# A change to a kernel

A Trainium2 kernel in raw Bass. Each change is traced through the code before it is run; then its result is given, and at the end why.

## The inputs

From the reference program:

~~~python
D_MODEL = 1024
BATCH = 1
SEQ = 1024
DEPTH = 1
DEC_BATCH = 8
DEC_SEQ = 16
PAST_LEN = 128
CHUNK = 64
W_A = 512
CONV_A_WIDTH = 3
N_HEADS = 4
HEAD_K = 128
HEAD_V = 128
W_QK = N_HEADS * HEAD_K
W_VV = N_HEADS * HEAD_V
W_QKV = 2 * W_QK + W_VV
CONV_QKV_WIDTH = 4
D_FF = 4 * D_MODEL
IN_SIZES = (W_A, W_A, W_A, W_QKV, W_VV, N_HEADS, N_HEADS, D_MODEL, D_MODEL)
IN_WIDTH = 3 * W_A + W_QKV + W_VV + 2 * N_HEADS + 2 * D_MODEL
EPS = 1e-6
kernel_name = "hybrid_stream_gconv_gdn_step"
_drawn_inputs = setup_inputs
def setup_inputs(seed: int = 0) -> dict:
    key = jax.random.key(seed)
    ks = jax.random.split(key, 24)
    f32 = jnp.float32
    nrm = lambda k, s, sc: jax.random.normal(k, s, f32) * sc
    dt = jnp.exp(jax.random.uniform(ks[10], (DEPTH, N_HEADS), f32, np.log(1e-3), np.log(1e-1)))
    return {
        "x_prompt": nrm(ks[0], (BATCH, SEQ, D_MODEL), 1.0),
        "x_sample": nrm(ks[1], (DEC_BATCH, DEC_SEQ, D_MODEL), 1.0),
        "state_conv_a": nrm(ks[2], (DEPTH, DEC_BATCH, CONV_A_WIDTH - 1, W_A), 1.0),
        "state_conv_qkv": nrm(ks[3], (DEPTH, DEC_BATCH, CONV_QKV_WIDTH - 1, W_QKV), 1.0),
        "state_delta": nrm(ks[4], (DEPTH, DEC_BATCH, N_HEADS, HEAD_K, HEAD_V), HEAD_K ** -0.5),
        "norm1_g": 1.0 + nrm(ks[5], (DEPTH, D_MODEL), 0.02),
        "w_in": nrm(ks[6], (DEPTH, D_MODEL, IN_WIDTH), D_MODEL ** -0.5),
        "conv_a_w": nrm(ks[7], (DEPTH, CONV_A_WIDTH, W_A), CONV_A_WIDTH ** -0.5),
        "w_a_out": nrm(ks[8], (DEPTH, W_A, D_MODEL), W_A ** -0.5),
        "conv_qkv_w": nrm(ks[9], (DEPTH, CONV_QKV_WIDTH, W_QKV), CONV_QKV_WIDTH ** -0.5),
        "a_log": jnp.log(jax.random.uniform(ks[11], (DEPTH, N_HEADS), f32, 1.0, 16.0)),
        "dt_bias": dt + jnp.log(-jnp.expm1(-dt)),
        "onorm_g": 1.0 + nrm(ks[12], (DEPTH, HEAD_V), 0.02),
        "w_b_out": nrm(ks[13], (DEPTH, W_VV, D_MODEL), W_VV ** -0.5),
        "w_o": nrm(ks[14], (DEPTH, D_MODEL, D_MODEL), D_MODEL ** -0.5),
        "norm2_g": 1.0 + nrm(ks[15], (DEPTH, D_MODEL), 0.02),
        "w_up": nrm(ks[16], (DEPTH, D_MODEL, D_FF), D_MODEL ** -0.5),
        "w_down": nrm(ks[17], (DEPTH, D_FF, D_MODEL), D_FF ** -0.5),
        "final_g": 1.0 + nrm(ks[18], (D_MODEL,), 0.02),
    }
def setup_inputs(seed=0):
    import zlib
    import numpy as np
    out = dict(_drawn_inputs(seed))
    spreads = {}
    factors = {'onorm_g': 8.0, 'norm2_g': 3.423, 'final_g': 2.896}
    for name, (base, spread) in spreads.items():
        noise = np.random.default_rng([zlib.crc32(name.encode()), seed]).standard_normal(out[name].shape)
        drawn = base * np.exp(spread * noise) if base else spread * noise
        out[name] = __import__('jax').numpy.asarray(drawn.astype(out[name].dtype))
    for name, factor in factors.items():
        out[name] = (out[name] * factor).astype(out[name].dtype)
    return out
~~~

## The kernel

This version passes the check below. Parts that the changes do not touch are left out, as marked.

~~~python
from contextlib import ExitStack
import numpy as np
import concourse.bass as bass
from concourse import mybir
ACT = mybir.ActivationFunctionType
ALU = mybir.AluOpType
F32 = mybir.dt.float32
F32R = mybir.dt.float32r
P = 128
D = 1024
KD = D // P
ROWS_P, STREAMS, SLEN = 1024, 8, 16
# ... lines 13 to 15 left out
NW = ROWS // NT
WA = 512
TA = WA // P
H = 4
WQKV = 1536
# ... lines 21 to 83 left out
        ps = stack.enter_context(nc.psum_tensor("ps", [P, 8, 512], F32))
# ... lines 85 to 112 left out
class Builder:
    def __init__(self, nc, stack, ps, at, mem, con, vec, ba, stat, half, hist_q, hist_a, xn_hi, xn_lo,
                 rows, qkv, ident, ones):
        self.nc, self.stack, self.ps, self.at, self.mem = nc, stack, ps, at, mem
# ... lines 117 to 120 left out
    def sems(self, *names):
        self.n_sems += 1
        made = [self.nc.alloc_semaphore(name=f"{n}_{self.n_sems}") for n in names]
# ... lines 124 to 140 left out
    def front(self, table, norm1_g, norm2_g, conv_qkv_w, conv_a_w, onorm_g, state_conv_qkv, state_conv_a,
              x_prompt, x_sample, w_in, a_log, dt_bias):
        nc, ps, stat = self.nc, self.ps, self.stat
        L, S0 = padded(4)
        A = L - 3
# ... lines 146 to 168 left out
        squared, mean, rooted, scaled_ok, turned, n_hi, n_lo = self.sems(
# ... lines 170 to 179 left out
        self.z_out = z_out = self.sems(*(f"z_out{f}" for f in range(H)))
# ... lines 181 to 185 left out
        bank = lambda f, g: nth[f, g] % 4
# ... lines 187 to 196 left out
        with nc.Block() as block:
            @block.sync
            def _(sp):
# ... lines 200 to 235 left out
                for f in range(H):
                    sp.wait_ge(z_evac, NT * (f + 1))
                    sp.dma_start(self.z_store[f], z_sb[f % 2]).then_inc(z_out[f], 16)
            @block.scalar
            def _(act):
# ... lines 241 to 246 left out
                def rounded(r):
                    act.wait_ge(turned, r + 1)
# ... lines 249 to 346 left out
            def _(pool):
# ... lines 348 to 351 left out
                for r in range(RT):
                    pool.wait_ge(mean, r + 1)
                    nc.gpsimd.tensor_tensor(stat[:, 2, r:r + 1], stat[:, 1, r:r + 1], self.half[:, 0:1],
                                            ALU.pow).then_inc(rooted, 1)
            @block.vector
            def _(dve):
# ... lines 358 to 361 left out
                def scale(r):
                    if r == 0:
                        dve.wait_ge(gain_in, 16)
                    if r >= 2:
                        dve.wait_ge(turned, r - 1)
                    dve.wait_ge(rooted, r + 1)
# ... lines 368 to 472 left out
                for f in range(H):
                    if f + 2 < H:
                        rest(TQ + f + 2)
                    if f >= 2:
                        dve.wait_ge(z_out[f - 2], 16)
# ... lines 478 to 482 left out
            def _(pe):
                def turn(r):
# ... lines 485 to 490 left out
                    last.then_inc(turned, 1)
# ... lines 492 to 543 left out
                for tile in range(2, TZ):
# ... lines 545 to 552 left out
                    if tile == 7:
                        pe.wait_ge(gate_dve, 20)
                        mm, con = nc.tensor.matmul, self.con
# ... lines 556 to 588 left out
    def delta(self, state_delta, p_delta, s_delta, conv_prompt, conv_sample):
# ... lines 590 to 595 left out
        for n in range(2):
            b = {k: small(f"{k}{n}", H, P) for k in ("dec", "ft", "egb", "kt", "vp", "pt", "ti", "tt")}
            b["qkg"] = small(f"qkg{n}", 2, H, P)
            b["qg"], b["kg"] = b["qkg"][:, 0, :, :], b["qkg"][:, 1, :, :]
            b["ww"], b["on"] = b["ti"], b["vp"]
# ... lines 601 to 603 left out
        state, sd, junk = small("state", H, P), small("sd", H, P), small("junk", H, P)
        lanes[0]["yy"], lanes[1]["yy"] = small("yy0", H, P), small("yy1", H + 1, P // 2)
        assert t[0] <= self.mem.h + RT * D * 4 - 4864
        self.delta_lanes(self.gates, self.egls, s_all, state, sd, junk, lanes, state_delta, p_delta, s_delta,
                         conv_prompt, conv_sample)
    def delta_lanes(self, v, egls, s_all, state, sd, junk, lanes, state_delta, p_delta, s_delta,
                    conv_prompt, conv_sample):
        nc, ps, con, qkv = self.nc, self.ps, self.con, self.qkv
        SAMPLE = RT - 1
        gain = self.vec[:, V_ON:V_ON + 1]
        signals = ("ngc", "sg", "gb", "kk", "pq", "ktr", "vtr", "dif", "dec", "egb", "kks", "fm", "ft", "pt", "kt", "vp",
                   "kg", "qg", "x", "yy", "t0", "tr", "tt", "tt6", "p", "ti", "fin", "tl", "ks", "rr", "u", "ww", "o", "s",
                   "sq", "osq", "f", "on", "otr", "oout", "ksq", "kn", "sigma", "k4", "vr", "qtr", "qsq", "qn")
        sem = [dict(zip(signals, self.sems(*(f"{s}{n}_done" for s in signals)))) for n in range(2)]
        tails_turned, tails_out, tails_stored, yy_cleared = self.sems("tails_turned", "tails_out", "tails_stored", "yy_cleared")
        M_TAIL = 3 * (1 + STREAMS)
        tails = self.at("state_rows", [M_TAIL, WQKV], F32, self.mem.t + 2 * 10 * 2048)
        state_done, sd_done, s_in, sv_made, sv_kept, wx_done, s_halves, s_decayed, s_out, stored = self.sems(
            "state_done", "sd_done", "s_in", "sv_made", "sv_kept", "wx_done", "s_halves", "s_decayed", "s_out", "stored")
        SV_BANKS, CHANGE_BANKS = (2, 7), (4, 6, 0, 2)
        HP, TOP = P // 2, LEVELS - 1
        bank = lambda n: ps[:, n, :].rearrange("p (h c) -> p h c", c=P)
# ... lines 626 to 629 left out
        part = lambda which, n: qkv[:, which * H:(which + 1) * H, n * P:(n + 1) * P]
# ... lines 631 to 633 left out
        per_row = lambda name, n: v[name][:, n, :, None].to_broadcast([P, H, P])
        table = lambda col, n: con[:, None, col + kind(n) * P:col + (kind(n) + 1) * P].to_broadcast([P, H, P])
        whole = lambda l: con[:, None, C_LEV + (l > 0) * P:C_LEV + ((l > 0) + 1) * P].to_broadcast([P, H, P])
        level = lambda l: con[:, None, C_HALF + (l - 1) * HP:C_HALF + l * HP].to_broadcast([P, H, HP])
# ... lines 638 to 643 stand in the diff
            @block.sync
            def _(sp):
                sp.wait_ge(tails_out, 1)
                sp.dma_start(conv_prompt.rearrange("l b t c -> (l b t) c"), tails[0:3, :]).then_inc(tails_stored, 16)
                sp.dma_start(conv_sample.rearrange("l s t c -> (l s t) c"), tails[3:M_TAIL, :]).then_inc(tails_stored, 16)
# ... lines 649 to 651 left out
                sp.wait_ge(state_done, RT - 1)
                sp.dma_start(p_delta[0, 0].rearrange("h k v -> k h v"), state[:, :, :]).then_inc(stored, 16)
# ... lines 654 to 656 left out
                sp.wait_ge(stored, 16 * (H + 1))
                for f in range(H):
                    sp.wait_ge(self.z_out[f], 16)
# ... lines 660 to 684 stand in the diff
                        mul(s_all[:, h, :, :], s_all[:, h, :, :], egls[:, :, h:h + 1].to_broadcast([P, STREAMS, P])
                            ).then_inc(s_decayed, 1)
                def rooted(n):
                    b, s, c, _ = of(n)
# ... lines 689 to 709 stand in the diff
                copy = nc.scalar.copy
                def exps(n):
                    b, s, c, z = of(n)
                    act.wait_ge(s["dif"], c + 1)
                    nc.scalar.activation(b["dec"][:, :, :], b["dec"][:, :, :], ACT.Exp).then_inc(s["dec"], 1)
                def grown(n):
                    b, s, c, z = of(n)
                    if c:
                        act.wait_ge(s["kg"], c)
                        act.wait_ge(s["qg"], c)
                    nc.scalar.activation(b["egb"][:, :, :], bank(z + 2), ACT.Exp).then_inc(s["egb"], 1)
                def turned(n):
                    b, s, c, z = of(n)
                    act.wait_ge(s["tr"], c + 1)
                    copy(b["tt"][:, :, :], bank(z + 2)).then_inc(s["tt6"], 1)
                def taken(n, l):
                    b, s, c, z = of(n)
                    if l < last_level(n):
                        act.wait_ge(s["p"], 5 * c + l)
                        copy(even(b["ti"], l), blocks(bank(z + 1)[:, :, 0:HP], l)).then_inc(s["ti"], 1)
# ... lines 730 to 736 stand in the diff
                    for h in range(H):
                        nc.scalar.activation(junk[:, h, :], bank(z + 1)[:, h, :], ACT.Square,
                                             accum_out=v["osum"][:, n, h:h + 1]).then_inc(s["sq"], 1)
                def key_squares(n):
                    b, s, c, z = of(n)
# ... lines 742 to 761 stand in the diff
                def keys(n):
                    b, s, c, z = of(n)
                    if c:
# ... lines 765 to 774 left out
                def back(n):
                    b, s, c, z = of(n)
                    act.wait_ge(s["otr"], c + 1)
                    nc.scalar.activation(part(0, n), bank(z + 3), ACT.Copy, scale=gain).then_inc(s["oout"], 1)
                def stream_products(x):
                    act.wait_ge(sv_made, x + 1)
                    copy(qkv[:, 2 * H:2 * H + 2, 2 * x * P:2 * (x + 1) * P],
                         ps[:, SV_BANKS[x], :].rearrange("p (w c) -> p w c", w=2)).then_inc(sv_kept, 1)
                key_squares(0)
# ... lines 784 to 820 stand in the diff
                back(SAMPLE - 1)
                back(SAMPLE)
            @block.vector
            def _(dve):
                tensor = nc.vector.tensor_tensor
                def differences(n):
                    b, s, c, z = of(n)
                    dve.wait_ge(s["ngc"], c + 1)
                    dve.wait_ge(s["gb"], c + 1)
                    tensor(b["dec"][:, :, :], bank(z + 2), b["dec"][:, :, :], ALU.add).then_inc(s["dif"], 1)
                def scaled_keys(n):
                    b, s, c, z = of(n)
                    dve.wait_ge(s["sg"], c + 1)
                    dve.wait_ge(s["kk"], c + 1)
                    tensor(b["ft"][:, :, :], bank(z), b["ft"][:, :, :], ALU.mult).then_inc(s["kks"], 1)
                def decayed(n):
                    b, s, c, z = of(n)
                    dve.wait_ge(s["dec"], c + 1)
                    dve.wait_ge(s["kks"], c + 1)
                    tensor(b["ft"][:, :, :], b["ft"][:, :, :], b["dec"][:, :, :], ALU.mult).then_inc(s["fm"], 1)
                def factors(n):
                    b, s, c, z = of(n)
                    dve.wait_ge(s["fm"], c + 1)
                    tensor(b["ft"][:, :, :], idb, b["ft"][:, :, :], ALU.subtract).then_inc(s["ft"], 1)
                def queries(n):
                    b, s, c, z = of(n)
                    dve.wait_ge(s["pq"], c + 1)
                    tensor(b["pt"][:, :, :], bank(z + 1), b["dec"][:, :, :], ALU.mult).then_inc(s["pt"], 1)
                def key_norms(n):
                    b, s, c, z = of(n)
                    dve.wait_ge(s["ksq"], H * (c + 1))
# ... lines 852 to 859 left out
                def values(n):
                    b, s, c, z = of(n)
                    dve.wait_ge(s["vr"], c + 1)
                    dve.wait_ge(s["vtr"], c + 1)
                    tensor(b["vp"][:, :, :], bank(z + 3), per_row("vr", n), ALU.mult).then_inc(s["vp"], 1)
# ... lines 865 to 870 stand in the diff
                def turned(n, l):
                    b, s, c, z = of(n)
                    if l <= last_level(n):
                        dve.wait_ge(s["ti"], 5 * c + l - 1)
                        nc.vector.transpose(flat(b["tt"]), flat(b["ti"])).then_inc(s["tt"], 1)
                def masked(n, l):
                    b, s, c, z = of(n)
                    if l <= last_level(n):
                        dve.wait_ge(s["x"], TOP * c + l)
                        if n == SAMPLE and l == last_level(n):
                            tensor(b["yy"][:, :, :], bank(z), whole(l), ALU.mult).then_inc(s["yy"], 1)
                        else:
                            tensor(blocks(packed(b["yy"]), l), even(bank(z), l), blocks(level(l), l), ALU.mult).then_inc(s["yy"], 1)
                def solved(n):
                    b, s, c, z = of(n)
                    dve.wait_ge(s["fin"], c + 1)
                    if n == SAMPLE:
                        nc.vector.tensor_copy(b["tt"][:, :, :], bank(z + 1)).then_inc(s["tl"], 1)
                    else:
                        nc.vector.tensor_copy(b["tt"][0:HP, :, HP:P], bank(z + 1)[0:HP, :, HP:P]).then_inc(s["tl"], 1)
                def rest(n):
                    b, s, c, z = of(n)
                    dve.wait_ge(s["ks"], (n + 1) // 2 if n % 2 else n // 2)
# ... lines 894 to 896 left out
                def weighted(n):
                    b, s, c, z = of(n)
                    dve.wait_ge(s["u"], c + 1)
                    tensor(b["ww"][:, :, :], bank(z), per_row("sigma", n), ALU.mult).then_inc(s["ww"], 1)
                def carry(n):
                    b, s, c, z = of(n)
                    dve.wait_ge(s["s"], c + 1)
                    if n:
                        dve.wait_ge(sd_done, n)
                        tensor(state[:, :, :], bank(z + 2), sd[:, :, :], ALU.add).then_inc(state_done, 1)
                    else:
                        nc.vector.tensor_copy(state[:, :, :], bank(z + 2)).then_inc(state_done, 1)
                def mean(n):
                    b, s, c, z = of(n)
                    dve.wait_ge(s["qsq"], H * (c + 1))
                    nc.vector.tensor_scalar(v["q_eps"][:, n, :], v["qsum"][:, n, :], 4 * EPS, P * EPS, ALU.add, ALU.mult
                                            ).then_inc(s["qn"], 1)
                    dve.wait_ge(s["sq"], H * (c + 1))
# ... lines 915 to 917 left out
                def spread(h):
                    ww = lanes[SAMPLE % 2]["ww"]
                    tensor(qkv[:, H + h, 0:STREAMS * P].rearrange("p (s c) -> p s c", c=P),
                           ww[:, h, None, :].to_broadcast([P, STREAMS, P]),
                           con[:, C_SEQ:C_SEL, None].to_broadcast([P, STREAMS, P]), ALU.mult).then_inc(wx_done, 1)
# ... lines 923 to 927 left out
                        tensor(s_all[:, h, 4 * x:4 * x + 4, :], s_all[:, h, 4 * x:4 * x + 4, :], bank(CHANGE_BANKS[j % 4]),
                               ALU.add).then_inc(s_out, 1)
# ... lines 930 to 982 stand in the diff
                mean(SAMPLE - 1)
                dve.wait_ge(sem[SAMPLE % 2]["ww"], SAMPLE // 2 + 1)
                dve.wait_ge(sem[1]["kg"], SAMPLE // 2)
                spread(0)
                spread(1)
                mean(SAMPLE)
                spread(2)
                spread(3)
# ... lines 991 to 993 left out
            def _(pe):
                mm, turn = nc.tensor.matmul, nc.tensor.transpose
                def spread(n):
                    b, s, c, z = of(n)
                    if n >= 2:
                        pe.wait_ge(state_done, n - 1)
                    for h in range(H):
                        last = turn(bank(z + 2)[:, h, :], v["gc"][:, n, h:h + 1].to_broadcast([P, P]), self.ident)
                    last.then_inc(s["gb"], 1)
                def key_products(n):
                    b, s, c, z = of(n)
                    for h in range(H):
                        last = mm(bank(z)[:, h, :], part(1, n)[:, h, :], part(1, n)[:, h, :], start=True, stop=True)
                    last.then_inc(s["kk"], 1)
                def query_products(n):
                    b, s, c, z = of(n)
                    if c:
                        pe.wait_ge(s["on"], H * c)
                    for h in range(H):
                        last = mm(bank(z + 1)[:, h, :], part(1, n)[:, h, :], part(0, n)[:, h, :], start=True, stop=True)
                    last.then_inc(s["pq"], 1)
                def turn_keys(n):
                    b, s, c, z = of(n)
                    if n == 2:
                        pe.wait_ge(s["qsq"], H)
                    elif c:
                        pe.wait_ge(s["rr"], c if n % 2 else c - 1)
                    for h in range(H):
                        last = turn(bank(z + 3)[:, h, :], part(1, n)[:, h, :], self.ident)
                    last.then_inc(s["ktr"], 1)
                def turn_values(n):
                    b, s, c, z = of(n)
                    if c:
                        pe.wait_ge(s["oout"], c)
                    else:
                        pe.wait_ge(s["ksq"], H)
                        pe.wait_ge(s["kt"], H)
                    for h in range(H):
                        last = turn(bank(z + 3)[:, h, :], part(2, n)[:, h, :], self.ident)
                    last.then_inc(s["vtr"], 1)
                def turn_queries(n):
                    b, s, c, z = of(n)
                    pe.wait_ge(s["vp"], c + 1)
                    for h in range(H):
                        last = turn(bank(z + 3)[:, h, :], part(0, n)[:, h, :], self.ident)
                    last.then_inc(s["qtr"], 1)
                def level_begin(n, l):
                    b, s, c, z = of(n)
                    if l > last_level(n):
                        return
                    if l == 1:
# ... lines 1045 to 1057 stand in the diff
                        return
                    if l == 1:
                        pe.wait_ge(s["pt"], c + 1)
                    if l == TOP:
                        pe.wait_ge(s["tt6"], c + 1)
                    else:
                        pe.wait_ge(s["tt"], 5 * c + l)
                    pe.wait_ge(s["yy"], 6 * c + l)
                    if l < last_level(n):
                        if l == 1 and c == 0:
                            pe.wait_ge(yy_cleared, 2)
                        for h in range(H):
                            last = mm(bank(z + 1)[:, h, :], b["tt"][:, h, :], flat(b["yy"])[:, h * HP:h * HP + P],
                                      start=True, stop=True)
                        last.then_inc(s["p"], 1)
                    elif n == SAMPLE:
                        for h in range(H):
                            last = mm(bank(z + 1)[:, h, :], b["yy"][:, h, :], b["tt"][:, h, :], start=True, stop=True)
                        last.then_inc(s["fin"], 1)
                    else:
                        for h in range(H):
                            last = mm(bank(z + 1)[:, h, :], flat(b["yy"])[:, h * HP:h * HP + P], b["tt"][:, h, :],
                                      start=True, stop=True)
                        last.then_inc(s["fin"], 1)
                def state_rows(n):
                    b, s, c, z = of(n)
                    pe.wait_ge(s["kg"], c + 1)
                    pe.wait_ge(s["qsq"], H * (c + 1))
                    pe.wait_ge(state_done, n)
                    for h in range(H):
                        last = mm(bank(z + 3)[:, h, :], b["kg"][:, h, :], state[:, h, :], start=True, stop=True)
                    last.then_inc(s["ks"], 1)
                def stream_products(x):
                    b, s, c, z = of(SAMPLE)
                    if x == 0:
                        pe.wait_ge(s["kg"], c + 1)
                        pe.wait_ge(s["qg"], c + 1)
                        pe.wait_ge(s_in, 16 * H)
                    else:
                        pe.wait_ge(sem[1]["rr"], SAMPLE // 2)
                    out = ps[:, SV_BANKS[x], :].rearrange("p (w h c) -> p w h c", w=2, h=2)
                    for h in range(2):
                        for r in range(STREAMS):
                            rows = slice(r * SLEN, (r + 1) * SLEN)
                            last = mm(out[:, :, h, rows], s_all[:, 2 * x + h, r, :], b["qkg"][:, :, 2 * x + h, rows],
                                      start=True, stop=True)
                    last.then_inc(sv_made, 1)
                def stream_key_rows():
# ... lines 1106 to 1109 left out
                    last.then_inc(s["ks"], 1)
                def stream_query_rows():
                    b, s, c, z = of(SAMPLE)
                    for h in range(H):
                        mm(bank(z + 1)[:, h, :], sv(0, h), self.ident, start=(h == 0), stop=False)
                def solve(n):
                    b, s, c, z = of(n)
                    pe.wait_ge(s["tl"], c + 1)
                    if n:
                        pe.wait_ge(s["rr"], (n + 1) // 2 if n % 2 else n // 2)
                    for h in range(H):
                        last = mm(bank(z)[:, h, :], b["tt"][:, h, :], b["vp"][:, h, :], start=True, stop=True)
                    last.then_inc(s["u"], 1)
                def state_part(n):
# ... lines 1124 to 1126 left out
                    pe.wait_ge(s["qg"], c + 1)
                    for h in range(H):
                        mm(bank(z + 1)[:, h, :], b["qg"][:, h, :], state[:, h, :], start=(h == 0), stop=False)
                def output(n):
                    b, s, c, z = of(n)
                    pe.wait_ge(s["ww"], c + 1)
                    for h in range(H):
                        last = mm(bank(z + 1)[:, h, :], b["pt"][:, h, :], b["ww"][:, h, :], start=(n == 0),
                                  stop=(n == 0 or h == H - 1))
                    last.then_inc(s["o"], 1)
# ... lines 1137 to 1142 stand in the diff
                def new_streams(h):
                    b, s, c, z = of(SAMPLE)
                    pe.wait_ge(wx_done, h + 1)
                    if h == 0:
                        pe.wait_ge(state_done, SAMPLE)
                        pe.wait_ge(s["kt"], H * (c + 1))
                    for x in range(2):
# ... lines 1150 to 1152 left out
                        mm(ps[:, CHANGE_BANKS[j % 4], :], b["kt"][:, h, :], qkv[:, H + h, x * 512:(x + 1) * 512],
                           start=True, stop=True).then_inc(s_halves, 1)
                def turn_output(n):
                    b, s, c, z = of(n)
                    pe.wait_ge(s["on"], H * (c + 1))
                    if valid(n + 2):
                        pe.wait_ge(s["ksq"], H * (c + 2))
                        pe.wait_ge(s["kt"], H * (c + 2))
                    for h in range(H):
                        last = turn(bank(z + 3)[:, h, :], b["on"][:, h, :], self.ident)
                    last.then_inc(s["otr"], 1)
# ... lines 1164 to 1225 stand in the diff
                output(SAMPLE)
                new_streams(0)
                turn_output(SAMPLE - 1)
# ... lines 1229 to 1232 left out
    def middle(self, w_in, w_b_out, w_a_out, a_prompt, a_sample):
        nc, ps = self.nc, self.ps
        L, S0 = padded(3)
        A = L - 2
# ... lines 1237 to 1253 left out
        for col, first in ((COL_GB, True), (0, None), (COL_GA, False)):
            if first is None:
                UNITS += [(kind, f) for f in range(TA) for kind in ("C", "X", "B")]
            else:
                for i in range(KD // 2):
                    UNITS += [("gb" if first else "ga", 2 * i), ("gb" if first else "ga", 2 * i + 1),
                              ("yb" if first else "ya", i)]
# ... lines 1261 to 1263 left out
        for u, (kind, m) in enumerate(UNITS):
            tiles = (2 * m, 2 * m + 1) if kind in ("yb", "ya") else (m,)
            THIRDS += [(u, tile, g) for tile in tiles for g in range(NT)]
            if (kind, m) == ("ga", 0):
                THIRDS.append((u, "tails", 0))
        nth = {x: n for n, x in enumerate(THIRDS)}
        last_third = {u: n for n, (u, tile, _) in enumerate(THIRDS) if tile != "tails"}
        by_act = lambda n: UNITS[THIRDS[n][0]][0] in ("gb", "ga", "C") and THIRDS[n][1] != "tails"
# ... lines 1272 to 1279 left out
        done_at = [sum(tile != "tails" for _, tile, _ in THIRDS[:n + 1]) for n in range(len(THIRDS))]
        unit_of = {x: n for n, x in enumerate(UNITS)}
        bank = lambda u, tile, g: nth[u, tile, g] % 8
# ... lines 1283 to 1287 left out
        cleared, hist, conv, a_hi, a_lo, summed, tails_turned, tails_stored = self.sems(
# ... lines 1289 to 1300 left out
        with nc.Block() as block:
            @block.sync
            def _(sp):
# ... lines 1304 to 1320 left out
                for u in range(2, NU):
                    load(u)
                    if u == unit_of["ya", 0] + 1:
                        sp.wait_ge(dve_evac, evac[nth[unit_of["ga", 0], "tails", 0]])
# ... lines 1325 to 1328 left out
            def _(act):
# ... lines 1330 to 1374 left out
            def _(dve):
# ... lines 1376 to 1442 left out
                for u in range(NU):
# ... lines 1444 to 1456 left out
                    if u == unit_of["ga", 0]:
                        dve.wait_ge(a_lo, TA)
                        dve.wait_ge(tails_turned, 1)
                        nc.vector.tensor_copy(back[:, :], ps[0:18, nth[u, "tails", 0] % 8, :]).then_inc(dve_evac, 1)
            @block.tensor
            def _(pe):
                for n, (u, tile, g) in enumerate(THIRDS):
# ... lines 1464 to 1466 left out
                    if tile == "tails":
# ... lines 1468 to 1470 left out
                        last.then_inc(tails_turned, 1)
# ... lines 1472 to 1480 left out
                    ks = 4 if y else KD
# ... lines 1482 to 1487 left out
    def close(self, w_o, x_prompt, x_sample, norm2_g, w_up, w_down, final_g, y_prompt, y_sample):
        nc, ps, stat = self.nc, self.ps, self.stat
# ... lines 1490 to 1509 left out
        gain_in, mix_hi, mix_lo, wo_done, added, squared, mean, rooted, scaled_ok = self.sems(
            "gain_in", "mix_hi", "mix_lo", "wo_done", "added", "squared", "mean", "rooted", "scaled_ok")
        wo_freed, turned, n_hi, n_lo = self.sems("wo_freed", "turned", "n_hi", "n_lo")
# ... lines 1513 to 1526 left out
        with nc.Block() as block:
            @block.sync
            def _(sp):
# ... lines 1530 to 1569 left out
            def _(act):
# ... lines 1571 to 1587 left out
                def rounded(r):
                    act.wait_ge(turned, r + 1)
# ... lines 1590 to 1647 left out
            def _(pool):
                for r in range(RT):
                    pool.wait_ge(mean, r + 1)
                    nc.gpsimd.tensor_tensor(stat[:, 2, r:r + 1], stat[:, 1, r:r + 1], self.half[:, 0:1],
                                            ALU.pow).then_inc(rooted, 1)
# ... lines 1653 to 1657 left out
            def _(dve):
# ... lines 1659 to 1667 left out
                def add_x(r):
# ... lines 1669 to 1672 left out
                    for half in range(2):
                        part = rows[:, r, half * 512:(half + 1) * 512]
                        dve.wait_ge(wo_done, 2 * r + half + 1)
                        nc.vector.tensor_tensor(part, ps[:, 2 * (r % 2) + half, :], part, ALU.add).then_inc(added, 1)
# ... lines 1677 to 1680 left out
                def scale(r):
                    if r == 0:
                        dve.wait_ge(gain_in, 16)
                    else:
                        dve.wait_ge(turned, r)
                    dve.wait_ge(rooted, r + 1)
# ... lines 1687 to 1694 left out
                def hidden_third(c, g):
                    part = relu_t[:, g * NW:(g + 1) * NW]
                    dve.wait_ge(relu_done, 6 * c + 4 + g)
                    nc.vector.tensor_tensor(part, part, part, ALU.mult).then_inc(relu_sq, 1)
# ... lines 1699 to 1710 left out
                def add(c, n, r, half):
                    part = rows[:, r, half * 512:(half + 1) * 512]
                    dve.wait_ge(down_done, 2 * RT * c + (n + 1))
                    nc.vector.tensor_tensor(part, ps[:, 6 + n % 2, :], part, ALU.add).then_inc(summed, 1)
# ... lines 1715 to 1776 left out
            def _(pe):
# ... lines 1778 to 1785 left out
                def turn(r):
# ... lines 1787 to 1792 left out
                    last.then_inc(turned, 1)
# ... lines 1794 to 1907 left out
~~~

## The check

Each version is built for the chip and then run in the instruction-level simulator with its race detector on. The run must end, and the outputs must be finite and agree with the reference within bounds. A version can fail by a data race, a semaphore race, a deadlock, NaN or inf, wrong values, a read of memory that it has not written, or a refusal by the build. The simulator fills memory that was never written with NaN and refuses most reads of bytes that still belong to an earlier tile.

## Change 1, to the kernel above

~~~diff
--- before.py
+++ after.py
@@ -638,6 +638,7 @@
         sv = lambda which, h: qkv[:, 2 * H + which, h * P:(h + 1) * P]
         valid = lambda n: 0 <= n <= SAMPLE
         PERIODS = range(RT)
+        rows_read = lambda n: n // 2 - 1 if n % 2 == 0 else n // 2
         def of(n):
             return lanes[n % 2], sem[n % 2], n // 2, 4 * (n % 2)
         with nc.Block() as block:
@@ -660,25 +661,38 @@
             @block.gpsimd
             def _(pool):
                 mul = lambda out, x, y: nc.gpsimd.tensor_tensor(out, x, y, ALU.mult)
-                def tables(n):
+                def differences(n):
                     b, s, c, _ = of(n)
                     if c:
                         pool.wait_ge(s["pt"], c)
                     nc.gpsimd.tensor_tensor(b["dec"][:, :, :], table(C_NEG, n), per_row("gc", n), ALU.subtract
                                             ).then_inc(s["ngc"], 1)
+                def strict(n):
+                    b, s, c, _ = of(n)
                     if c:
                         pool.wait_ge(s["x"], TOP * c)
                     pool.wait_ge(s["sigma"], c + 1)
                     mul(b["ft"][:, :, :], table(C_STR, n), per_row("sigma", n)).then_inc(s["sg"], 1)
+                def value_scale(n):
+                    b, s, c, _ = of(n)
                     pool.wait_ge(s["k4"], c + 1)
                     nc.gpsimd.tensor_tensor(v["vr"][:, n, :], v["k4"][:, n, :], self.half[:, 44:44 + H], ALU.pow
                                             ).then_inc(s["vr"], 1)
-                def decayed(n):
+                def decayed_queries(n):
                     b, s, c, _ = of(n)
                     pool.wait_ge(s["egb"], c + 1)
-                    pool.wait_ge(s["ft"], c + 1)
+                    if c:
+                        pool.wait_ge(s["o"], c)
+                    mul(b["qg"], part(0, n), b["egb"][:, :, :]).then_inc(s["qg"], 1)
+                def decayed_keys(n):
+                    b, s, c, _ = of(n)
+                    pool.wait_ge(s["tt"], 5 * c + 1)
+                    if rows_read(n) > 0:
+                        pool.wait_ge(s["ks"], rows_read(n))
                     mul(b["kg"], part(1, n), b["egb"][:, :, :]).then_inc(s["kg"], 1)
-                    mul(b["qg"], part(0, n), b["egb"][:, :, :]).then_inc(s["qg"], 1)
+                def state_decay(n):
+                    pool.wait_ge(state_done, n)
+                    mul(sd[:, :, :], state[:, :, :], per_row("egl", n)).then_inc(sd_done, 1)
                 def stream_decays():
                     for h in range(H):
                         pool.wait_ge(sv_made, h // 2 + 1)
@@ -689,21 +703,26 @@
                     pool.wait_ge(s["osq"], c + 1)
                     nc.gpsimd.tensor_tensor(v["f"][:, n, :], v["osq"][:, n, :], self.half[:, 0:H], ALU.pow
                                             ).then_inc(s["f"], 1)
-                tables(0)
                 for b in lanes:
                     nc.gpsimd.memset(flat(b["yy"])[:, H * HP:H * HP + HP], 0.0).then_inc(yy_cleared, 1)
+                differences(0)
+                differences(1)
+                strict(0)
                 for period in PERIODS:
-                    B, A = period, period - 1
-                    if valid(A) and 0 < A < SAMPLE:
-                        pool.wait_ge(state_done, A)
-                        mul(sd[:, :, :], state[:, :, :], per_row("egl", A)).then_inc(sd_done, 1)
-                    decayed(B)
+                    B, old = period, period - 2
+                    if valid(old):
+                        rooted(old)
+                    value_scale(B)
+                    decayed_queries(B)
+                    decayed_keys(B)
                     if valid(B + 1):
-                        tables(B + 1)
-                    else:
-                        stream_decays()
-                    if valid(A):
-                        rooted(A)
+                        strict(B + 1)
+                    if 0 < B < SAMPLE:
+                        state_decay(B)
+                    if valid(B + 2):
+                        differences(B + 2)
+                stream_decays()
+                rooted(SAMPLE - 1)
                 rooted(SAMPLE)
             @block.scalar
             def _(act):
@@ -730,7 +749,9 @@
                 def squares(n):
                     b, s, c, z = of(n)
                     act.wait_ge(s["o"], c + 1)
-                    if n < SAMPLE:
+                    if n + 2 <= SAMPLE:
+                        act.wait_ge(s["ksq"], H * (c + 2))
+                    elif n < SAMPLE:
                         act.wait_ge(sem[(n + 1) % 2]["qsq"], H * ((n + 1) // 2 + 1))
                     else:
                         act.wait_ge(sem[(n - 1) % 2]["sq"], H * ((n - 1) // 2 + 1))
@@ -742,20 +763,20 @@
                     act.wait_ge(s["ktr"], c + 1)
                     if n == 1:
                         act.wait_ge(sem[0]["ksq"], H)
-                    elif n == 2:
-                        act.wait_ge(sem[0]["qsq"], H)
-                    elif n > 2:
-                        act.wait_ge(sem[(n - 3) % 2]["sq"], H * ((n - 3) // 2 + 1))
+                    elif n > 1:
+                        act.wait_ge(s["qsq"], H * c)
                     for h in range(H):
                         nc.scalar.activation(junk[:, h, :], bank(z + 3)[:, h, :], ACT.Square,
                                              accum_out=v["ksum"][:, n, h:h + 1]).then_inc(s["ksq"], 1)
                 def query_squares(n):
                     b, s, c, z = of(n)
                     act.wait_ge(s["qtr"], c + 1)
-                    if n < SAMPLE:
-                        act.wait_ge(sem[(n + 1) % 2]["ksq"], H * ((n + 1) // 2 + 1))
+                    if n == 0:
+                        act.wait_ge(sem[1]["ksq"], H)
+                    elif n < SAMPLE:
+                        act.wait_ge(sem[(n - 1) % 2]["sq"], H * ((n - 1) // 2 + 1))
                     else:
-                        act.wait_ge(sem[(n - 2) % 2]["sq"], H * ((n - 2) // 2 + 1))
+                        act.wait_ge(sem[(n - 1) % 2]["qsq"], H * ((n - 1) // 2 + 1))
                     for h in range(H):
                         nc.scalar.activation(junk[:, h, :], bank(z + 3)[:, h, :], ACT.Square,
                                              accum_out=v["qsum"][:, n, h:h + 1]).then_inc(s["qsq"], 1)
@@ -784,37 +805,34 @@
                 keys(0)
                 for period in PERIODS:
                     B, A, old = period, period - 1, period - 2
-                    prompt = valid(A) and A < SAMPLE
-                    if valid(B):
-                        exps(B)
-                    if prompt:
+                    if valid(old):
+                        squares(old)
+                    if valid(A):
+                        query_squares(A)
+                    exps(B)
+                    if valid(A):
                         taken(A, 4)
-                    if valid(old) and old < SAMPLE:
+                    if valid(old):
                         normed(old)
-                    if valid(B):
-                        grown(B)
-                    if prompt:
+                    if valid(A):
                         taken(A, 5)
                     if valid(old):
                         back(old)
-                    if prompt:
+                    grown(B)
+                    if valid(A):
                         turned(A)
-                    if valid(B):
-                        taken(B, 1)
+                    taken(B, 1)
                     if valid(B + 1):
                         key_squares(B + 1)
-                    if valid(B):
-                        taken(B, 2)
-                        if B == SAMPLE:
-                            stream_products(0)
-                        query_squares(B)
-                        if B == SAMPLE:
-                            stream_products(1)
-                        taken(B, 3)
-                    if valid(A):
-                        squares(A)
+                    taken(B, 2)
                     if valid(B + 1):
                         keys(B + 1)
+                    else:
+                        stream_products(0)
+                        query_squares(B)
+                        stream_products(1)
+                    taken(B, 3)
+                squares(SAMPLE - 1)
                 squares(SAMPLE)
                 normed(SAMPLE - 1)
                 normed(SAMPLE)
@@ -865,6 +883,8 @@
                 def first(n):
                     b, s, c, z = of(n)
                     dve.wait_ge(s["ft"], c + 1)
+                    if c:
+                        dve.wait_ge(s["o"], c)
                     tensor(b["tt"][:, :, :], b["ft"][:, :, :], whole(0), ALU.mult).then_inc(s["tt"], 1)
                     dve.wait_ge(s["tt"], 5 * c + 1)
                     nc.vector.transpose(flat(b["ti"]), flat(b["tt"])).then_inc(s["t0"], 1)
@@ -930,53 +950,44 @@
                 key_norms(0)
                 for period in PERIODS:
                     B, A, old = period, period - 1, period - 2
-                    prompt = valid(A) and A < SAMPLE
-                    if valid(B):
-                        differences(B)
-                    if prompt:
+                    differences(B)
+                    if valid(A):
                         masked(A, 4)
-                    if valid(old) and old < SAMPLE:
+                    if valid(old):
                         mean(old)
-                    if valid(B):
-                        scaled_keys(B)
-                        decayed(B)
-                    if prompt:
+                    scaled_keys(B)
+                    decayed(B)
+                    factors(B)
+                    if valid(A):
                         turned(A, 5)
-                    if valid(B):
-                        factors(B)
-                    if prompt:
                         masked(A, 5)
-                    if valid(B):
-                        first(B)
-                        queries(B)
-                    if prompt and A:
+                    first(B)
+                    queries(B)
+                    if A > 0:
                         rest(A)
-                    if valid(B):
-                        masked(B, 1)
-                    if prompt:
+                    masked(B, 1)
+                    if valid(A):
                         masked(A, 6)
+                    values(B)
+                    if B == 0:
+                        dve.wait_ge(self.z_out[2], 16)
+                        dve.wait_ge(self.z_out[3], 16)
+                        dve.wait_ge(tails_turned, 1)
+                        nc.vector.tensor_copy(tails[:, :].rearrange("p (b c) -> p b c", c=512),
+                                              ps[0:M_TAIL, 4:7, :]).then_inc(tails_out, 1)
+                    if valid(A):
                         solved(A)
-                    if valid(B):
-                        turned(B, 2)
-                        masked(B, 2)
+                    turned(B, 2)
+                    masked(B, 2)
+                    if valid(A):
+                        weighted(A)
+                    turned(B, 3)
                     if valid(B + 1):
                         key_norms(B + 1)
-                    if valid(B):
-                        values(B)
-                        if B == 0:
-                            dve.wait_ge(self.z_out[2], 16)
-                            dve.wait_ge(self.z_out[3], 16)
-                            dve.wait_ge(tails_turned, 1)
-                            nc.vector.tensor_copy(tails[:, :].rearrange("p (b c) -> p b c", c=512),
-                                                  ps[0:M_TAIL, 4:7, :]).then_inc(tails_out, 1)
-                    if prompt:
-                        weighted(A)
-                    if valid(B):
-                        turned(B, 3)
-                        masked(B, 3)
-                        turned(B, 4)
-                    if prompt:
+                    masked(B, 3)
+                    if valid(A):
                         carry(A)
+                    turned(B, 4)
                 rest(SAMPLE)
                 solved(SAMPLE)
                 weighted(SAMPLE)
@@ -1045,13 +1056,14 @@
                         pe.wait_ge(s["t0"], c + 1)
                     else:
                         pe.wait_ge(s["ti"], 5 * c + l - 1)
-                    for h in range(H):
-                        last = mm(bank(z)[:, h, :], b["ft"][:, h, :], b["ti"][:, h, :], start=True, stop=True)
-                    last.then_inc(s["x"], 1)
                     if l == TOP:
+                        pe.wait_ge(s["egb"], c + 1)
                         for h in range(H):
                             last = turn(bank(z + 2)[:, h, :], b["ti"][:, h, :], self.ident)
                         last.then_inc(s["tr"], 1)
+                    for h in range(H):
+                        last = mm(bank(z)[:, h, :], b["ft"][:, h, :], b["ti"][:, h, :], start=True, stop=True)
+                    last.then_inc(s["x"], 1)
                 def level_end(n, l):
                     b, s, c, z = of(n)
                     if l > last_level(n):
@@ -1137,6 +1149,7 @@
                 def new_state(n):
                     b, s, c, z = of(n)
                     pe.wait_ge(s["kt"], H * (c + 1))
+                    pe.wait_ge(s["ww"], c + 1)
                     for h in range(H):
                         last = mm(bank(z + 2)[:, h, :], b["kt"][:, h, :], b["ww"][:, h, :], start=True, stop=True)
                     last.then_inc(s["s"], 1)
@@ -1164,62 +1177,52 @@
                 turn_keys(0)
                 for period in PERIODS:
                     B, A, old = period, period - 1, period - 2
-                    prompt = valid(A) and A < SAMPLE
                     if B == 1:
                         pe.wait_ge(tails_out, 1)
-                    if valid(B):
-                        spread(B)
-                    if prompt:
+                    spread(B)
+                    if valid(A):
                         level_begin(A, 4)
-                    if valid(B):
-                        key_products(B)
-                    if prompt:
+                    key_products(B)
+                    if valid(A):
                         level_end(A, 4)
                         if A:
                             state_rows(A)
                         level_begin(A, 5)
-                    if valid(B):
-                        query_products(B)
+                    query_products(B)
                     if B == 0:
                         for f in range(TQ):
                             last = turn(ps[0:M_TAIL, 4 + f // 4, f % 4 * P:(f % 4 + 1) * P], self.tail[:, f, :], self.ident)
                         last.then_inc(tails_turned, 1)
-                    if prompt:
+                    if valid(A):
                         level_end(A, 5)
                     if valid(old):
                         turn_output(old)
-                    if valid(B):
-                        level_begin(B, 1)
-                    if prompt:
+                    level_begin(B, 1)
+                    if valid(A):
                         level_begin(A, 6)
-                    if valid(B):
-                        level_end(B, 1)
+                    level_end(B, 1)
+                    turn_values(B)
+                    if valid(A):
+                        level_end(A, 6)
+                    level_begin(B, 2)
                     if valid(B + 1):
                         turn_keys(B + 1)
-                    if prompt:
-                        level_end(A, 6)
-                    if valid(B):
-                        level_begin(B, 2)
-                        turn_values(B)
+                    else:
+                        stream_products(0)
+                    if valid(A):
+                        solve(A)
+                    level_end(B, 2)
+                    turn_queries(B)
                     if B == SAMPLE:
-                        stream_products(0)
-                    if prompt:
-                        solve(A)
-                    if valid(B):
-                        level_end(B, 2)
-                    if prompt:
+                        stream_products(1)
+                    if valid(A):
                         state_part(A)
-                    if valid(B):
-                        turn_queries(B)
-                        if B == SAMPLE:
-                            stream_products(1)
-                        level_begin(B, 3)
-                    if prompt:
+                    level_begin(B, 3)
+                    if valid(A):
+                        new_state(A)
+                    level_end(B, 3)
+                    if valid(A):
                         output(A)
-                    if valid(B):
-                        level_end(B, 3)
-                    if prompt:
-                        new_state(A)
                 stream_key_rows()
                 solve(SAMPLE)
                 stream_query_rows()
~~~

### Trace

**1. Hunks in order.**
- `rows_read` helper added.
- Pool: `tables` split into `differences`, `strict`, `value_scale`; `decayed` split into `decayed_queries`, `decayed_keys`; `state_decay` named. New waits on `o`, `tt`, `ks`; the wait on `ft` is gone. Loop reordered; `differences(1)` hoisted; `stream_decays` put after the loop.
- ACT: `squares`, `key_squares`, `query_squares` get new waits guarding `junk`; loop reordered, with `back(old)` now before `grown(B)`.
- DVE: `first` waits for `o`; loop reordered.
- PE: at `TOP` the turn precedes the product and waits for `egb`; `new_state` waits for `ww` and now precedes `output`; loop reordered.

With `SAMPLE = RT - 1`, nine tiles give periods 0 to 8. Tile n uses lane n%2, c = n//2, and banks z..z+3 with z = 4(n%2).

**2. Does `junk` stay ordered on ACT?**
- Period 1: `query_squares(0)` waits for `ksq` of tile 1. `key_squares(2)` waits for `qsq` ≥ 4, which is tile 0.
- Period 2: `squares(0)` waits for `ksq` ≥ 8 on lane 0, which is tile 2. `query_squares(1)` waits for tile 0's `sq`. `key_squares(3)` waits for tile 1's `qsq`.
- Period 8: `squares(6)` waits for `ksq` of tile 8, `query_squares(7)` for `sq` of 6, `query_squares(8)` for `qsq` of 7. Then `squares(7)` waits for `qsq` of 8, and `squares(8)` for `sq` of 7.

Each writer awaits its predecessor, which was issued earlier on the same queue. The chain is complete.

**3. `kg` and `rows_read`.** `state_rows` runs only for A ≥ 1, so lane 0's `ks` counts tiles 2, 4, 6 and lane 1's counts 1, 3, 5, 7. `decayed_keys(2)` gets 0, and nothing read tile 0's `kg`. Tile 3 waits for 1, tile 4 for 1, tile 8 for 3. All match the last reader. `tt` gets one increment from `first` and four from `turned`, so `5 * c + 1` is `first(n)`. That already implies `ft`.

**4. `qg`, `tt` and `ti` reuse.** `decayed_queries(n)` overwrites what `state_part(n-2)` read. PE matmuls complete in program order (the Trainium skill's TensorE page), and `output` follows `state_part`, so `o` ≥ c covers it. `first(n)` writes `tt` and `ti` (also `ww`); `solve`, `new_state` and `output` of n-2 precede that same `o`.

**5. `new_state` before `output`.** It reads `b["ww"]`, and the added `pe.wait_ge(s["ww"], c + 1)` supplies the missing edge. Its target, bank z+2, held the turned `ti`. `ww` follows `u`, `tl`, `fin`, and `fin` waited for `tt6`, so ACT has copied that bank. `carry(A)` overwrites `state` after `s`, which follows `state_part` on PE, and after `sd_done` ≥ A. `output(A)` still accumulates onto `state_part(A)`: between them only banks of the other lane and bank z+2 are written, so no `start` touches bank z+1.

**6. Other banks.**
- Bank z+2: `spread(2)` needs `state_done` ≥ 1, which is `carry(0)`. The turn at `TOP` waits for `egb`, so `grown` has finished reading. `grown` follows `exps` on ACT, which waited for `dif`, so ACT and DVE do not read that bank together.
- Bank z: `key_products(n)` follows `spread(n)`, whose `state_done` implies `s`, hence `ww` of n-2, hence `weighted` finished.
- Bank z+3: `turn_keys(2)` waits for `qsq` ≥ 4, `turn_keys(3)` and `turn_keys(4)` for `rr` ≥ 1. `turn_output(n)` waits for `ksq` and `kt` of n+2, and `turn_values(n+2)` for `oout`.
- Tails hold banks 4 to 6 in period 0. `turn_keys(1)` uses bank 7, and PE waits for `tails_out` before `spread(1)`.

**7. Middle-trip deadlock test, B = 4, A = 3, old = 2.**
- ACT starts with `squares(2)`; `o` came from the end of PE's period 3. `query_squares(3)` has its `qtr` from period 3.
- PE's `state_rows(3)` needs that `qsq`, `kg` from Pool's period 3, and `state_done` ≥ 3 from `carry(2)`.
- `query_products(4)` needs `on` of 2. `normed(2)` needs `f`, Pool's first instruction of the period, which needs `mean(2)` after `masked(3,4)`; PE issued that `x` earlier.
- `factors(4)` needs `sg`, from Pool's `strict(4)` in period 3. `turn_output(2)` then has `on`; `back(2)` frees ACT for `grown(4)` and `turned(3)`.
- `values(4)` needs `vtr` after `level_end(4,1)`, and `vr` from `value_scale(4)`. The latter precedes Pool's wait on `egb`, so it is available.
- `solve(3)`, `weighted(3)` and `new_state(3)` follow without needing ACT's `taken(4,3)`. `keys(5)`, moved ahead of `taken(4,3)`, may wait for `s` or `o` of tile 3 in left-out lines; PE reaches both without `taken(4,3)`.
- Pool's `state_decay(4)` waits for `carry(3)`, whose `sd_done` came in period 3.

No cycle appears.

**8. First and last trips.** Pool begins with both memsets, then `differences(0)` and `differences(1)`, which need nothing, and `strict(0)` needs `key_norms(0)`, issued before DVE's loop. Whether lane 1's `dec` overlays an older buffer depends on left-out allocation; lane 0's `dec` and both `yy` were already written equally early.
In period 8, `stream_products(0)` needs `kg` and `qg` of 8, which Pool issues without needing it. `query_squares(8)` needs `qtr`, reached after `level_end(8,2)`. `stream_products(1)` needs `rr` of 7, already issued. The order on ACT and PE agrees.

**9. Does moving `back(old)` ahead of `grown(B)` lose an edge?** `back(0)` writes `part(0, 0)`, which Pool's `decayed_queries(0)` reads. Formerly `grown(2)`, with its wait for `qg` ≥ 1, preceded `back(0)`; now it follows. The printed `start=(n == 0)` in `output` suggests `state_part(0)` does nothing, though its opening is left out. For n ≥ 1, `state_part(n)` waits for `qg`, and `otr` carries it.
For n = 0 the remaining path is Pool's `rooted(0)`: `normed(0)` should follow `f` (its wait is left out), and `rooted(0)` is two periods after `decayed_queries(0)` on Pool. The skill's GPSIMD page warns that consecutive Pool instructions are no barrier between cores. However, each core finishes its share before starting the next instruction, and `f` signals only when all eight cores are done. So every core's share of `decayed_queries(0)` is finished by then. The hardware order stands; a detector ignoring in-order completion could still object.

**10. Weighing.** Operands are unchanged in kind: Pool's new functions touch only SBUF, and no new allocation occurs. Counts, banks and queue orders close. The riskiest access is `back(0)` over `part(0, 0)`, closed by `rooted(0)` signalling `f` behind `decayed_queries(0)` on Pool. A pass is the likeliest result, with a data race there or in left-out waits next.

Verdict before the run: it passes the check (chance of passing: 71 in 100).

### Result

The version passed the check. It also gave the right result on a Trainium2 chip.

## Why change 1 passed

A near version failed with a data race:

~~~text
RaceCondition: Single-core race (core 0)
READ(ti0_72_2291) without proper synchronization with prior op WRITE(ti0_72_2291) which is DVE instruction #242, but this READ is only synchronized with DVE instructions through #241.
Prior Instruction I-2991 : DVE TensorTensor wait:S[u0_done_10]>=1 out=[dt.float32@ti0_72_2291_set:[[512, 128], [1, 512]]] in=[dt.float32@ps_set:[[4096, 128], [1, 512]], dt.float32@sigma_52_100_set:[[36, 128], [1, 4], [0, 128]]] op=AluOpType.mult  update:S[ww0_done_10]++1
[cut]
~~~

From that version to this one:

~~~diff
--- before.py
+++ after.py
@@ -1150,4 +1150,5 @@
                     b, s, c, z = of(n)
                     pe.wait_ge(s["kt"], H * (c + 1))
+                    pe.wait_ge(s["ww"], c + 1)
                     for h in range(H):
                         last = mm(bank(z + 2)[:, h, :], b["kt"][:, h, :], b["ww"][:, h, :], start=True, stop=True)
~~~

The change moves `new_state(A)` ahead of `output(A)` on PE. Both read `b["ww"]`, which is the same memory as `ti` (`b["ww"], b["on"] = b["ti"], b["vp"]`) and is filled by DVE in `weighted`. Before the change, the wait `pe.wait_ge(s["ww"], c + 1)` in `output` came first on PE and covered `new_state` as well. After the move, `new_state` has only the wait on `kt`, whose signal stands in left-out lines; the race below shows that it does not cover DVE's write. The added `pe.wait_ge(s["ww"], c + 1)` restores the edge.

The near version lacks only that line. Its message names an unordered read of `ti0` against DVE instruction #242, I-2991: a multiply from PSUM by `sigma` that waits for `u0` ≥ 1 and increments `ww0`. That is `weighted` on lane 0, by the threshold of 1 tile 0. The reader is not named, but the one added line clears the race, so it is a matmul in `new_state(0)`. That read was covered through #241 only.

The rule is in the skill's overview: engines synchronize only through semaphores, so PE's place in the code orders nothing against DVE. Reading `ww` after the wait also implies `u`, `tl`, `fin` and `tt6`, so ACT has copied bank z+2 before `new_state` overwrites it.

The trace in hindsight. Step 5 decided it: it closed the read of `ww` with the added wait.

Step 8 is false where it says "both `yy` were already written equally early". Formerly the memsets followed `tables(0)`, with its waits on `sigma` and `k4`; now they precede both.

Step 9 is false in "the remaining path is Pool's `rooted(0)`". A printed path exists: `strict(1)` follows `decayed_queries(0)` on Pool, and its `sg` leads through `kks`, `fm`, `ft`, `t0`, `x`, `yy` and `p` to `taken(1, 1)`, which ACT issues before `back(0)`. Step 10 repeats the narrower reason and ranks that access above `new_state`.

Steps 7 and 9 leaned on left-out waits in `keys` and `normed`; step 8 left open the overlay under lane 1's `dec`. The pass settles these doubts for this build and inputs.

To carry over. When a reorder on one engine moves a reader ahead of another reader of the same buffer, check whether the semaphore wait it relied on belonged to the one it overtook, and look for that wait in the moved function, under any alias of the buffer.
